# Matmul tiling of the attention-value, compression and gated-output accumulators, gate-vector accumulation, and the hand-tuned issue tables

A Trainium2 kernel in Tile, reviewed for correctness before it was run.

## The reference

~~~python
import jax, jax.numpy as jnp
from jax import lax
import numpy as np
D_MODEL = 1024
BATCH = 1
SEQ = 256
DEPTH = 2
N_MIXERS = 2
HEAD_DIM = 64
N_HEADS = D_MODEL // HEAD_DIM
N_KV = 4
GQA = N_HEADS // N_KV
ROT_DIM = HEAD_DIM // 4
ROPE_THETA = 500000.0
NORM_EPS = 1e-6
Q_W = N_HEADS * HEAD_DIM
KV_W = N_KV * HEAD_DIM
CMP_LEN = 32
CMP_STRIDE = 16
CMP_HID = 4 * HEAD_DIM
SEL_BLOCK = 64
SEL_COUNT = 8
WINDOW = 256
NSA_Q_BLOCK = 32
NSA_IN = 2 * Q_W + 6 * KV_W + 3 * N_HEADS
MOBA_BLOCK = 256
MOBA_TOPK = 3
MOBA_Q_BLOCK = 8
MOBA_IN = 2 * Q_W + 2 * KV_W
N_A = (DEPTH + 1) // 2
N_B = DEPTH // 2
kernel_name = "nsa_moba_hybrid_adaln_trunk"
def rms_norm(x, g):
    xf = x.astype(jnp.float32)
    y = xf * lax.rsqrt(jnp.mean(xf * xf, axis=-1, keepdims=True) + NORM_EPS)
    return (y * g.astype(jnp.float32)).astype(x.dtype)
def rope_tables(pos):
    inv_freq = ROPE_THETA ** (-jnp.arange(0, ROT_DIM, 2, dtype=jnp.float32) / ROT_DIM)
    ang = pos.astype(jnp.float32)[..., None] * inv_freq
    return jnp.cos(ang), jnp.sin(ang)
def partial_rope(x, cos, sin):
    half = ROT_DIM // 2
    c = cos[:, :, None, :].astype(x.dtype)
    s = sin[:, :, None, :].astype(x.dtype)
    x1, x2, rest = x[..., :half], x[..., half:ROT_DIM], x[..., ROT_DIM:]
    return jnp.concatenate([x1 * c - x2 * s, x2 * c + x1 * s, rest], axis=-1)
def masked_softmax(s, mask):
    s = jnp.where(mask, s.astype(jnp.float32), -jnp.inf)
    m = jnp.max(s, axis=-1, keepdims=True)
    e = jnp.exp(s - jnp.where(jnp.isfinite(m), m, 0.0))
    return e / jnp.maximum(jnp.sum(e, axis=-1, keepdims=True), 1e-30)
def split_cols(a, widths):
    return jnp.split(a, np.cumsum(widths)[:-1].tolist(), axis=-1)
def cmp_to_sel_weights(n_cmp, n_sel):
    cs = np.arange(n_cmp)[:, None] * CMP_STRIDE
    ss = np.arange(n_sel)[None, :] * SEL_BLOCK
    shared = np.clip(np.minimum(cs + CMP_LEN, ss + SEL_BLOCK) - np.maximum(cs, ss), 0, None)
    return jnp.asarray(shared / CMP_LEN, dtype=jnp.float32)
def nsa_mixer(h, cos, sin, positions, w_in, w_out, q_g, k_g, cmp_pe, cmp_w1, cmp_b1, cmp_w2, gate_b):
    B, S, _ = h.shape
    q, kc, vc, ks, vs, kw, vw, gl, z = split_cols(h @ w_in, [Q_W] + [KV_W] * 6 + [3 * N_HEADS, Q_W])
    q = partial_rope(rms_norm(q.reshape(B, S, N_HEADS, HEAD_DIM), q_g), cos, sin)
    q = q.reshape(B, S, N_KV, GQA, HEAD_DIM)
    gates = jax.nn.sigmoid(gl + gate_b).reshape(B, S, N_KV, GQA, 3)
    scale = HEAD_DIM ** -0.5
    n_cmp = (S - CMP_LEN) // CMP_STRIDE + 1
    blk_idx = np.arange(n_cmp)[:, None] * CMP_STRIDE + np.arange(CMP_LEN)[None, :]
    cmp_end = blk_idx[:, -1]
    def compress(t, i):
        blocks = t.reshape(B, S, N_KV, HEAD_DIM)[:, blk_idx] + cmp_pe[i][None, None, :, None, :]
        flat = blocks.transpose(0, 1, 3, 2, 4).reshape(B, n_cmp, N_KV, CMP_LEN * HEAD_DIM)
        return jax.nn.gelu(flat @ cmp_w1[i] + cmp_b1[i]) @ cmp_w2[i]
    cos_c, sin_c = rope_tables(positions[:, cmp_end])
    k_cmp = partial_rope(rms_norm(compress(kc, 0), k_g[0]), cos_c, sin_c)
    v_cmp = compress(vc, 1)
    cmp_end_j = jnp.asarray(cmp_end, dtype=jnp.int32)
    n_sel = S // SEL_BLOCK
    k_sel = min(SEL_COUNT, n_sel)
    sel_w = cmp_to_sel_weights(n_cmp, n_sel)
    ks = partial_rope(rms_norm(ks.reshape(B, S, N_KV, HEAD_DIM), k_g[1]), cos, sin)
    ks_blk = ks.reshape(B, n_sel, SEL_BLOCK, N_KV, HEAD_DIM).transpose(0, 3, 1, 2, 4)
    vs_blk = vs.reshape(B, n_sel, SEL_BLOCK, N_KV, HEAD_DIM).transpose(0, 3, 1, 2, 4)
    pad = ((0, 0), (WINDOW, 0), (0, 0), (0, 0))
    kw_pad = jnp.pad(partial_rope(rms_norm(kw.reshape(B, S, N_KV, HEAD_DIM), k_g[2]), cos, sin), pad)
    vw_pad = jnp.pad(vw.reshape(B, S, N_KV, HEAD_DIM), pad)
    b_i = jnp.arange(B)[:, None, None, None]
    g_i = jnp.arange(N_KV)[None, None, :, None]
    sel_blocks = jnp.arange(n_sel)
    C = NSA_Q_BLOCK
    def q_block(ci):
        t0 = ci * C
        t = t0 + jnp.arange(C)
        qc = lax.dynamic_slice_in_dim(q, t0, C, axis=1)
        gc = lax.dynamic_slice_in_dim(gates, t0, C, axis=1)
        m_cmp = (cmp_end_j[None, :] <= t[:, None])[None, :, None, None, :]
        p_cmp = masked_softmax(jnp.einsum('bcgrd,bngd->bcgrn', qc, k_cmp) * scale, m_cmp)
        o_cmp = jnp.einsum('bcgrn,bngd->bcgrd', p_cmp.astype(v_cmp.dtype), v_cmp)
        imp = jnp.einsum('bcgrn,nj->bcgj', p_cmp, sel_w)
        cur = (t // SEL_BLOCK)[:, None]
        valid = sel_blocks[None, :] <= cur
        forced = (sel_blocks[None, :] == 0) | (sel_blocks[None, :] == cur) | (sel_blocks[None, :] == cur - 1)
        score = jnp.where(forced[None, :, None, :], jnp.inf,
                          jnp.where(valid[None, :, None, :], imp, -jnp.inf))
        _, sel = lax.top_k(score, k_sel)
        kg_sel = ks_blk[b_i, g_i, sel].reshape(B, C, N_KV, k_sel * SEL_BLOCK, HEAD_DIM)
        vg_sel = vs_blk[b_i, g_i, sel].reshape(B, C, N_KV, k_sel * SEL_BLOCK, HEAD_DIM)
        kpos = (sel[..., None] * SEL_BLOCK + jnp.arange(SEL_BLOCK)).reshape(B, C, N_KV, 1, k_sel * SEL_BLOCK)
        m_slc = kpos <= t[None, :, None, None, None]
        p_slc = masked_softmax(jnp.einsum('bcgrd,bcgnd->bcgrn', qc, kg_sel) * scale, m_slc)
        o_slc = jnp.einsum('bcgrn,bcgnd->bcgrd', p_slc.astype(vg_sel.dtype), vg_sel)
        kwc = lax.dynamic_slice_in_dim(kw_pad, t0, C + WINDOW, axis=1)
        vwc = lax.dynamic_slice_in_dim(vw_pad, t0, C + WINDOW, axis=1)
        kp = t0 - WINDOW + jnp.arange(C + WINDOW)
        dist = t[:, None] - kp[None, :]
        m_win = ((dist >= 0) & (dist < WINDOW) & (kp[None, :] >= 0))[None, :, None, None, :]
        p_win = masked_softmax(jnp.einsum('bcgrd,bkgd->bcgrk', qc, kwc) * scale, m_win)
        o_win = jnp.einsum('bcgrk,bkgd->bcgrd', p_win.astype(vwc.dtype), vwc)
        return gc[..., 0:1] * o_cmp + gc[..., 1:2] * o_slc + gc[..., 2:3] * o_win
    o = lax.map(q_block, jnp.arange(S // C))
    o = jnp.moveaxis(o, 0, 1).reshape(B, S, Q_W)
    return (o * jax.nn.silu(z)) @ w_out
def moba_mixer(h, cos, sin, w_in, w_out, q_g, k_g):
    B, S, _ = h.shape
    q, k, v, z = split_cols(h @ w_in, [Q_W, KV_W, KV_W, Q_W])
    q = partial_rope(rms_norm(q.reshape(B, S, N_HEADS, HEAD_DIM), q_g), cos, sin)
    q = q.reshape(B, S, N_KV, GQA, HEAD_DIM)
    k = partial_rope(rms_norm(k.reshape(B, S, N_KV, HEAD_DIM), k_g), cos, sin)
    v = v.reshape(B, S, N_KV, HEAD_DIM)
    scale = HEAD_DIM ** -0.5
    n_blk = -(-S // MOBA_BLOCK)
    pad = ((0, 0), (0, n_blk * MOBA_BLOCK - S), (0, 0), (0, 0))
    k_pad = jnp.pad(k, pad)
    v_pad = jnp.pad(v, pad)
    k_blk = k_pad.reshape(B, n_blk, MOBA_BLOCK, N_KV, HEAD_DIM)
    k_mean = jnp.mean(k_blk.astype(jnp.float32), axis=2).astype(k.dtype)
    k_blk_t = k_blk.transpose(0, 3, 1, 2, 4)
    v_blk_t = v_pad.reshape(B, n_blk, MOBA_BLOCK, N_KV, HEAD_DIM).transpose(0, 3, 1, 2, 4)
    k_top = min(MOBA_TOPK, n_blk - 1)
    b_i = jnp.arange(B)[:, None, None, None, None]
    g_i = jnp.arange(N_KV)[None, None, :, None, None]
    blk = jnp.arange(n_blk)
    C = MOBA_Q_BLOCK
    def q_block(ci):
        t0 = ci * C
        t = t0 + jnp.arange(C)
        qc = lax.dynamic_slice_in_dim(q, t0, C, axis=1)
        own = t0 // MOBA_BLOCK
        bstart = own * MOBA_BLOCK
        k_own = lax.dynamic_slice_in_dim(k_pad, bstart, MOBA_BLOCK, axis=1)
        v_own = lax.dynamic_slice_in_dim(v_pad, bstart, MOBA_BLOCK, axis=1)
        kpos = bstart + jnp.arange(MOBA_BLOCK)
        m_own = jnp.broadcast_to((kpos[None, :] <= t[:, None])[None, :, None, None, :],
                                 (B, C, N_KV, GQA, MOBA_BLOCK))
        s_own = jnp.einsum('bcgrd,bkgd->bcgrk', qc, k_own) * scale
        if k_top > 0:
            s_gate = jnp.einsum('bcgrd,bjgd->bcgrj', qc, k_mean).astype(jnp.float32)
            s_gate = jnp.where(blk < own, s_gate, -jnp.inf)
            _, sel = lax.top_k(s_gate, k_top)
            kg = k_blk_t[b_i, g_i, sel]
            vg = v_blk_t[b_i, g_i, sel].reshape(B, C, N_KV, GQA, k_top * MOBA_BLOCK, HEAD_DIM)
            s_past = jnp.einsum('bcgrd,bcgrkld->bcgrkl', qc, kg).reshape(B, C, N_KV, GQA, k_top * MOBA_BLOCK) * scale
            m_past = jnp.broadcast_to((sel < own)[..., None],
                                      (B, C, N_KV, GQA, k_top, MOBA_BLOCK)).reshape(B, C, N_KV, GQA, k_top * MOBA_BLOCK)
            p = masked_softmax(jnp.concatenate([s_past, s_own], axis=-1),
                               jnp.concatenate([m_past, m_own], axis=-1)).astype(v.dtype)
            n_past = k_top * MOBA_BLOCK
            return (jnp.einsum('bcgrn,bcgrnd->bcgrd', p[..., :n_past], vg)
                    + jnp.einsum('bcgrk,bkgd->bcgrd', p[..., n_past:], v_own))
        p = masked_softmax(s_own, m_own).astype(v.dtype)
        return jnp.einsum('bcgrk,bkgd->bcgrd', p, v_own)
    o = lax.map(q_block, jnp.arange(S // C))
    o = jnp.moveaxis(o, 0, 1).reshape(B, S, Q_W)
    return (o * jax.nn.silu(z)) @ w_out
def setup_inputs(seed: int = 0) -> dict:
    key = jax.random.key(seed)
    ks = jax.random.split(key, 20)
    D = D_MODEL
    def nrm(k, shape, s):
        return jax.random.normal(k, shape, jnp.float32) * s
    x = nrm(ks[0], (BATCH, SEQ, D), 1.0)
    c = nrm(ks[1], (BATCH, D), 1.0)
    offset = jax.random.randint(ks[2], (BATCH, 1), 0, 4096, dtype=jnp.int32)
    positions = offset + jnp.arange(SEQ, dtype=jnp.int32)[None, :]
    return {
        "x": x,
        "c": c,
        "positions": positions,
        "norm_g": 1.0 + nrm(ks[3], (DEPTH, D), 0.02),
        "ada_w": nrm(ks[4], (DEPTH, D, 3 * D), 0.5 * D ** -0.5),
        "ada_b": nrm(ks[5], (DEPTH, 3 * D), 0.02),
        "nsa_w_in": nrm(ks[6], (N_A, D, NSA_IN), D ** -0.5),
        "nsa_w_out": nrm(ks[7], (N_A, Q_W, D), Q_W ** -0.5),
        "nsa_q_norm": 1.0 + nrm(ks[8], (N_A, HEAD_DIM), 0.02),
        "nsa_k_norm": 1.0 + nrm(ks[9], (N_A, 3, HEAD_DIM), 0.02),
        "nsa_cmp_pe": nrm(ks[10], (N_A, 2, CMP_LEN, HEAD_DIM), 0.1),
        "nsa_cmp_w1": nrm(ks[11], (N_A, 2, CMP_LEN * HEAD_DIM, CMP_HID), (CMP_LEN * HEAD_DIM) ** -0.5),
        "nsa_cmp_b1": nrm(ks[12], (N_A, 2, CMP_HID), 0.02),
        "nsa_cmp_w2": nrm(ks[13], (N_A, 2, CMP_HID, HEAD_DIM), CMP_HID ** -0.5),
        "nsa_gate_b": nrm(ks[14], (N_A, 3 * N_HEADS), 0.1),
        "moba_w_in": nrm(ks[15], (N_B, D, MOBA_IN), D ** -0.5),
        "moba_w_out": nrm(ks[16], (N_B, Q_W, D), Q_W ** -0.5),
        "moba_q_norm": 1.0 + nrm(ks[17], (N_B, HEAD_DIM), 0.02),
        "moba_k_norm": 1.0 + nrm(ks[18], (N_B, HEAD_DIM), 0.02),
    }
def reference(x, c, positions, norm_g, ada_w, ada_b, nsa_w_in, nsa_w_out, nsa_q_norm, nsa_k_norm,
              nsa_cmp_pe, nsa_cmp_w1, nsa_cmp_b1, nsa_cmp_w2, nsa_gate_b,
              moba_w_in, moba_w_out, moba_q_norm, moba_k_norm):
    cos, sin = rope_tables(positions)
    cond = jax.nn.silu(c)
    for i in range(DEPTH):
        shift, scale, gate = jnp.split(cond @ ada_w[i] + ada_b[i], 3, axis=-1)
        h = rms_norm(x, norm_g[i]) * (1 + scale[:, None, :]) + shift[:, None, :]
        j = i // N_MIXERS
        if i % N_MIXERS == 0:
            y = nsa_mixer(h, cos, sin, positions, nsa_w_in[j], nsa_w_out[j], nsa_q_norm[j], nsa_k_norm[j],
                          nsa_cmp_pe[j], nsa_cmp_w1[j], nsa_cmp_b1[j], nsa_cmp_w2[j], nsa_gate_b[j])
        else:
            y = moba_mixer(h, cos, sin, moba_w_in[j], moba_w_out[j], moba_q_norm[j], moba_k_norm[j])
        x = x + gate[:, None, :] * y
    return x
_drawn_inputs = setup_inputs
def setup_inputs(seed=0):
    import zlib
    import numpy as np
    out = dict(_drawn_inputs(seed))
    spreads = {}
    factors = {'norm_g': 8.0,
     'ada_b': 5.996,
     'nsa_q_norm': 8.0,
     'nsa_k_norm': 8.0,
     'nsa_cmp_pe': 8.0,
     'nsa_cmp_b1': 8.0,
     'nsa_gate_b': 8.0,
     'moba_q_norm': 8.0,
     'moba_k_norm': 8.0}
    for name, (base, spread) in spreads.items():
        noise = np.random.default_rng([zlib.crc32(name.encode()), seed]).standard_normal(out[name].shape)
        drawn = base * np.exp(spread * noise) if base else spread * noise
        out[name] = __import__('jax').numpy.asarray(drawn.astype(out[name].dtype))
    for name, factor in factors.items():
        out[name] = (out[name] * factor).astype(out[name].dtype)
    return out
~~~

## The kernel before

This version failed with a data race:

~~~text
PsumBankConflict: PSUM bank conflict (core 0): PE WRITE(ps_3_207) and the earlier PE WRITE(ps_3_207) both use PSUM bank 3, partitions 0-31, and nothing orders them: the earlier instruction is PE instruction #720 and engine PE is only synchronized with PE instructions through #707. PSUM collision: two Tensor Engine matmuls from different row tiles (stationary operands at SBUF partitions 0 and 32, tiling mode 32x128) write the same PSUM bank quadrant (partitions 0-127 and 0-127) without ordering. The PE array runs different row tiles of one tiling mode concurrently; on trn2 this is NRT error 1004 (PSUM_COLLISION) at 4 or more fp32 columns per matmul and silently wrong sums at 1-2 columns. Order the two with a semaphore wait, or put them on different banks. (neuron-cc's scheduler fences such pairs, in a pass concourse does not run; Tile serializes the accesses to each PSUM bank.)
Prior Instruction I-1486 :  PE Matmult wait:S[Activation_49]>=126 out=[dt.float32@ps_3_207_set:[[512, 128], [1, 256]]] in=[dt.float32@pcT_1_1465_set:[[256, 32], [1, 256]], dt.float32@Vbd_132_set:[[256, 32], [1, 128]]] start_tensor_calc=True stop_tensor_calc=False tile_size=(32, 128) tile_position=(0, 0) 
Current Instruction I-1487 :  PE Matmult out=[dt.float32@ps_3_207_set+256:[[512, 128], [1, 256]]] in=[dt.float32@pcT_1_1465_set+8192:[[256, 32], [1, 256]], dt.float32@Vbd_132_set+8192:[[256, 32], [1, 128]]] start_tensor_calc=False stop_tensor_calc=False tile_size=(32, 128) tile_position=(32, 0) 
~~~

Parts that the change does not touch are left out, as marked.

~~~python
from contextlib import ExitStack, contextmanager, nullcontext
import concourse.bass as bass
import concourse.tile as tile
from concourse import mybir
from concourse._compat import with_exitstack
from concourse.masks import make_identity
from concourse.tensor_handle import PSumTensorHandle, SBTensorHandle
F32 = mybir.dt.float32
F32R = mybir.dt.float32r
BF16 = mybir.dt.bfloat16
I32 = mybir.dt.int32
AF = mybir.ActivationFunctionType
OP = mybir.AluOpType
AX = mybir.AxisListType
P = 128
S = 256
D = 1024
HEADS = 16
KVH = 4
HD = 64
EPS = 1e-6
MASKED = -2e38
INV_FREQ = [float(500000.0 ** (-j / 8.0)) for j in range(8)]
TWO_PI = (6.28125, 0.0019350051879882812, 3.019916050062982e-07)
ROUND = 12582912.0
SIN = [1.0, -1 / 6, 1 / 120, -1 / 5040, 1 / 362880, -1 / 39916800, 1 / 6227020800]
COS = [1.0, -1 / 2, 1 / 24, -1 / 720, 1 / 40320, -1 / 3628800, 1 / 479001600, -1 / 87178291200]
ROW_C, ROW_G, ROW_ADA, ROW_B1, ROW_PE, ROWS = 0, 8, 24, 72, 76, 108
TICK = 10240 / 3
DEEP = 2e4
TILED, LATER, PAUSE, SWITCH = -0.5, 0, 93.0, 440.0
SHORT_ROWS, SMALL, BEHIND, EARLY_RATE = 1.1, 7e4, 5500.0, 348.0
ISSUE, FIRST_BYTE, RATE, LANDED = 450.0, 1500.0, 315.0, 700.0
LATER_BY = [
    (109, 110, -64), (255, 255, 155), (307, 310, -51), (316, 317, -56), (330, 330, 298), (350, 350, 26),
    (404, 404, -523), (418, 418, -148), (458, 458, 188), (564, 564, 165), (575, 575, 105), (581, 582, 328),
    (590, 591, 340), (592, 593, 157), (642, 642, 137), (656, 657, -300), (670, 670, -135), (769, 769, -427),
    (773, 773, -171), (796, 796, -102), (826, 826, -43), (853, 856, -25), (880, 880, 210), (883, 884, -96),
    (886, 886, -96), (999, 999, -31), (1001, 1003, -92), (1004, 1005, -26), (1020, 1020, -107), (1027, 1027, 99),
    (1030, 1031, 164), (1042, 1042, -53), (1046, 1046, 311), (1085, 1085, -83), (1090, 1090, 40), (1112, 1116, -127),
    (1118, 1120, -96), (1122, 1125, -108), (1129, 1129, -284), (1268, 1268, -48), (1270, 1270, -191),
    (1294, 1294, -82), (1295, 1298, -309), (1301, 1302, -136), (1418, 1423, -294), (1823, 1826, -396),
    (1835, 1835, 117), (1848, 1848, 80), (1850, 1850, 121), (1865, 1865, 132), (1870, 1870, 104), (1917, 1917, 72),
    (1963, 1964, 313), (1970, 1970, -194), (1972, 1972, -191), (1989, 1989, 241), (2002, 2002, 64), (2014, 2014, 133),
    (2016, 2016, 149), (2083, 2083, 241), (2274, 2274, -138), (2279, 2279, -44), (2295, 2295, 224), (2479, 2479, 324),
]
SHIFT = {i: d for a, b, d in LATER_BY for i in range(a, b + 1)}
HOLD = {
    120: 16500, 167: 22100, 305: 52600, 312: 37600, 383: 32300, 385: 34800, 390: 48600, 395: 51100, 499: 79600,
    503: 79600, 951: 114700, 1239: 173400, 1371: 179400, 1543: 193600, 1558: 197000, 1625: 208400, 1715: 225000,
    1717: 227500, 1746: 205600, 2238: 273000,
}
class Tag:
    def __init__(self, name, pool, n, bufs, dtype, space):
        self.name, self.pool, self.n, self.bufs, self.dtype, self.space = name, pool, n, bufs, dtype, space
        self.tiles, self.slots = [], {}
        self.free = [(0.0, k) for k in range(bufs)]
        self.next = 0
class Plan:
    SEEN = {"T": 197.0, "A": 162.0, "V": 148.0, "G": 200.0, "S": 200.0}
    AHEAD = 250.0
    START = {"T": 1500.0, "A": 790.0, "V": 1500.0, "G": 5800.0, "S": 190.0}
    def __init__(self, nc):
        self.nc = nc
        self.engines = {"T": nc.tensor, "A": nc.scalar, "V": nc.vector, "G": nc.gpsimd, "S": nc.sync}
        self.ops, self.tags, self.tiles, self.history, self.masks = [], {}, {}, {}, {}
        self.level, self.open, self.count = 0, None, 0
        for e in self.engines:
            setattr(self, e, Proxy(self, e))
    def tag(self, name, pool, n, bufs, dtype=F32, space=bass.MemoryType.SB):
        self.tags[name] = Tag(name, pool, n, bufs, dtype, space)
    def tile(self, tag, *dims):
        t = self.tags[tag]
# ... lines 74 to 79 left out
        assert size <= t.n, (tag, dims)
        self.tiles[name] = {"tag": t, "place": len(t.tiles), "left": 0, "slot": None, "end": 0.0}
        t.tiles.append(name)
        ap = handle.ap()[:, :size]
        if len(dims) > 1:
            letters = "abcdef"[:len(dims)]
            ap = ap.rearrange(f"p ({' '.join(letters)}) -> p {' '.join(letters)}", **dict(zip(letters, dims)))
        return ap
# ... lines 88 to 99 left out
    def _new(self, engine):
        op = {"id": len(self.ops), "engine": engine, "calls": [], "deps": set(), "needs": set(), "cost": 0.0,
              "level": self.level, "end": None, "columns": 0.0}
        self.ops.append(op)
        return op
    def _mask(self, ap):
        key = (ap.offset, ap.ap, ap.tensor.name)
        if key not in self.masks:
            (row, rows), *free = ap.ap
            p0, off = divmod(ap.offset, row) if row else (0, ap.offset)
            m = 1
            for step, n in free:
# ... lines 112 to 119 left out
    def _touch(self, op, ap, write):
        name = ap.tensor.name
        if name in self.tiles:
            op["needs"].add(name)
        p0, p1, m = self._mask(ap)
        psum = str(ap.space).endswith(bass.MemoryType.PSUM)
# ... lines 126 to 129 left out
        for entry in seen:
            other, w, q0, q1, k = entry
            hit = other != op["id"] and (write or w) and q0 < p1 and p0 < q1 and k & m
            if hit:
                op["deps"].add(other)
# ... lines 135 to 208 left out
    def issue(self, opening=()):
# ... lines 210 to 212 left out
        for op in ops:
            op["wait"] = len(op["deps"])
            for d in op["deps"]:
                after[d].append(op["id"])
# ... lines 217 to 251 left out
        for op in ops:
            op["at"], op["key"] = HOLD.get(op["id"], 0.0), op["id"] + SHIFT.get(op["id"], 0)
            if not op["wait"]:
                ready[op["engine"]].append(op)
        done = 0
        while done < len(ops):
# ... lines 258 to 350 left out
            for a in after[op["id"]]:
                b = ops[a]
                b["at"] = max(b["at"], end if e == b["engine"] == "T" else seen)
                b["wait"] -= 1
                if not b["wait"]:
                    ready[b["engine"]].append(b)
            for method, args, kw in op["calls"]:
# ... lines 358 to 361 left out
    def _real(self, a):
# ... lines 363 to 366 left out
        if k not in tag.slots:
            pool = tag.pool() if callable(tag.pool) else tag.pool
            tag.slots[k] = pool.tile([P, tag.n], tag.dtype, name=f"{tag.name}_{k}", tag=f"{tag.name}_{k}", bufs=1)
# ... lines 370 to 400 left out
):
    nc = tc.nc
    ctx.enter_context(tc.manual_schedule())
    const = ctx.enter_context(tc.tile_pool(name="const", bufs=1))
    work = ctx.enter_context(tc.tile_pool(name="work", bufs=1))
    psum = ctx.enter_context(tc.tile_pool(name="psum", bufs=1, space=bass.MemoryType.PSUM))
    plan = Plan(nc)
    T, A, V, G, Q = plan.T, plan.A, plan.V, plan.G, plan.S
    tile_of = plan.tile
    FIRST_OF_ALL, URGENT, CHAIN, FILL = -2, -1, 0, 1
    early = {"ctx": tc.tile_pool(name="early", bufs=1)}
    early["pool"] = early["ctx"].__enter__()
    late = {}
    def open_late():
        early["ctx"].__exit__(None, None, None)
        late["pool"] = ctx.enter_context(tc.tile_pool(name="attn", bufs=1))
    KP = 2
    W1_HOME = ("p", "zT")
    SPINS = 8
    START = [("s", 2, 2), ("k", 1), ("s", 4, 2), ("k", 2), ("s", 6, 2), ("k", 3)]
# ... lines 421 to 437 left out
    ATTN = {"qg": (1024, 5, F32R), "zT": (512, 4, F32), "p": (512, 6, F32),
# ... lines 439 to 445 left out
    R = tile_of("y", P)[:ROWS - 8]
    RC = tile_of("rot", P)[0:8]
    ROWV = tile_of("y", 432)[0:1]
    PR = tile_of("rs2", 2, P)[0:2]
    X = const.tile([P, 2, D], F32, name="X")
    NB = tile_of("gate", 6, HD)
    GBIAS = const.tile([P, 48], F32, name="GBIAS")
# ... lines 453 to 468 left out
    identF = const.tile([P, P], F32, name="identF")
    make_identity(nc, identF)
    condz = const.tile([P, 8, 32], F32, name="condz")
    nc.gpsimd.memset(condz, 0.0)
    invf = const.tile([P, 8], F32, name="invf")
    for j in range(8):
        nc.gpsimd.memset(invf[:, j:j + 1], INV_FREQ[j])
    selP = const.tile([P, 2], F32, name="selP")
# ... lines 477 to 479 left out
    selC = const.tile([P, 2, KVH, 16], F32, name="selC")
# ... lines 481 to 487 left out
    causal = const.tile([P, 3 * P], BF16, name="causal")
    nc.gpsimd.memset(causal, 0.0)
    keep(causal[:, P:2 * P], [[-1, P]], 0)
    maskC = const.tile([P, 2, 16], F32, name="maskC")
# ... lines 492 to 494 left out
    ones = const.tile([P, P], F32, name="ones")
    nc.gpsimd.memset(ones, 1.0)
    identR = const.tile([P, P], F32R, name="identR")
    V.tensor_copy(identR, identF)
    emask = const.tile([P, 2], F32, name="emask")
    V.tensor_reduce(emask, identF.rearrange("p (j e n) -> p e j n", e=2, n=16), axis=AX.XY, op=OP.add)
    RT = const.tile([P, ROWS], F32, name="RT")
# ... lines 502 to 506 left out
    sg = const.tile([P, 8], F32, name="sg")
# ... lines 508 to 569 left out
    def parts_of(t, into=None):
# ... lines 571 to 575 left out
        return hi, lo
    def ada_piece(l, kk, c0, n, tag="raw"):
        step = 1024 // n
        return load(bass.AP(tensor=ada_w.tensor, offset=ada_w.offset + (l * D + kk * P) * 3 * D + c0,
                            ap=[[3 * D, P], [P * 3 * D, step], [1, n]]), tag)
    def ada_rows(l, cs, n, loaded=None):
        acc = tile_of("ps", 512)
        step = min(1024 // n, 4)
        level = plan.level if loaded else FILL
        for kk in range(8):
            if kk % step == 0:
                w = loaded[kk // step] if loaded else [ada_piece(l, kk, c0, n) for c0 in cs]
            run = max(step, 2) if n > P else 4
            if kk % run == run - 1:
                with plan.at(level), plan.group():
                    for k in range(kk - run + 1, kk + 1):
                        for s in range(2):
                            j = s * 2 + k % 2
                            T.matmul(acc[32 * j:32 * j + 32, :n], condz[:, k, :], w[s][:, k % step, :],
                                     start=(k < 2), stop=(k >= 6), tile_position=(0, 32 * j))
            if kk % step == step - 1 and kk < 7:
                yield
        g = tile_of("row", n)
# ... lines 599 to 603 left out
    AB = {l: const.tile([P, 2, 8], F32, name=f"AB{l}") for l in range(2)}
    def ada_ss(l, k0, nk, loaded=None):
        g = yield from ada_rows(l, (k0 * P, D + k0 * P), nk * P, loaded)
        t = tile_of("ps", 512)
        with plan.group():
            for q in range(nk):
                if l:
                    T.transpose(t[:, q * P:(q + 1) * P], g[:, q * P:(q + 1) * P], identF)
                else:
                    T.matmul(t[:, 2 * q:2 * q + 2], g[:, q * P:(q + 1) * P], selP, start=True, stop=True)
        if l:
            tv = tile_of("ss", nk, 2)
            V.tensor_reduce(tv, t[:, 0:nk * P].rearrange("p (q s h z) -> p q s h z", q=nk, s=2, h=2)[:, :, :, :, 0],
                            axis=AX.X, op=OP.add)
        else:
            tv = t[:, 0:2 * nk].rearrange("p (q s) -> p q s", s=2)
        b = ROW_ADA + 24 * l + k0
        a_, b_ = AB[l][:, 0, k0:k0 + nk], AB[l][:, 1, k0:k0 + nk]
        if nk == 1:
            V.tensor_scalar(a_, tv[:, :, 1], RT1[:, b + 8:b + 9], RT[:, ROW_G + 8 * l + k0:ROW_G + 8 * l + k0 + 1],
                            op0=OP.add, op1=OP.mult)
            V.tensor_add(b_, tv[:, :, 0], RT[:, b:b + nk])
            return
        V.tensor_add(a_, tv[:, :, 1], RT[:, b + 8:b + 8 + nk])
        V.scalar_tensor_tensor(a_, a_, 1.0, RT[:, ROW_G + 8 * l + k0:ROW_G + 8 * l + k0 + nk], op0=OP.add, op1=OP.mult)
        V.tensor_add(b_, tv[:, :, 0], RT[:, b:b + nk])
    def ada_all():
        acc = tile_of("ps", 512)
        for kk in range(8):
            w = [ada_piece(1, kk, c0, D)[:, 0] for c0 in (0, D)]
            with plan.at(FILL), plan.group():
                for s in range(2):
                    for h in range(2):
                        j = 2 * s + h
                        T.matmul(acc[32 * j:32 * j + 32], condz[:, kk], w[s][:, 512 * h:512 * h + 512],
                                 start=(kk == 0), stop=(kk == 7), tile_position=(0, 32 * j))
            if kk < 7:
                yield
        g = tile_of("row", 512)
        A.copy(g, acc)
        t = tile_of("ps", 512)
        with plan.group():
            for q in range(4):
                T.transpose(t[:, q * P:(q + 1) * P], g[:, q * P:(q + 1) * P], identF)
        tv = t.rearrange("p (q s h z) -> p s h q z", q=4, s=2, h=2)[:, :, :, :, 0]
        a_, b_ = (AB[1][:, s].rearrange("p (h q) -> p h q", h=2) for s in range(2))
        def rt(at):
            return RT[:, at:at + 8].rearrange("p (h q) -> p h q", h=2)
        V.tensor_add(a_, tv[:, 1], rt(ROW_ADA + 32))
        V.scalar_tensor_tensor(a_, a_, 1.0, rt(ROW_G + 8), op0=OP.add, op1=OP.mult)
        V.tensor_add(b_, tv[:, 0], rt(ROW_ADA + 24))
    gates_of = {}
    def ada_gate(l):
        gate = gates_of[l] = tile_of("gate", D)
        bias = bass.AP(tensor=ada_b.tensor, offset=ada_b.offset + l * 3 * D + 2 * D, ap=[[D, 1], [1, D]])
        G.memset(gate, 0.0)
        Q.dma_start(gate[0:1], bias)
        for kk in range(8):
            w = ada_piece(l, kk, 2 * D, D)[:, 0, :]
            with plan.at(FILL):
                V.scalar_tensor_tensor(gate, w, condz[:, kk, 0:1], gate, op0=OP.mult, op1=OP.add)
            yield
        for s in range(2):
            t = tile_of("ps", 512)
            with plan.at(FILL):
                T.matmul(t, ones, gate[:, s * 512:(s + 1) * 512], start=True, stop=True)
                A.copy(gate[:, s * 512:(s + 1) * 512], t)
    side = []
    def beside(n=1):
        for _ in range(n):
            while side and next(side[0], side) is side:
                side.pop(0)
    def at_once(steps):
        for _ in steps:
            pass
    HT = const.tile([P, 2, 8, S], F32R, name="HT")
    def h_parts(hv, k0, nk, t0, nt):
        sl = (slice(k0, k0 + nk), slice(t0, t0 + nt))
        hi, lo = HT[:, 0, sl[0], sl[1]], HT[:, 1, sl[0], sl[1]]
        A.copy(hi, hv)
        V.tensor_sub(lo, hv, hi.bitcast(F32))
    def affine(dst, src, l, kt, eng):
        a_, b_ = AB[l][:, 0, kt:kt + 1], AB[l][:, 1, kt:kt + 1]
        if eng is A:
            A.activation(dst, src, AF.Identity, bias=b_, scale=a_)
        else:
            V.tensor_scalar(dst, src, a_, b_, op0=OP.mult, op1=OP.add)
    def x_scaled(m):
        xs = tile_of("n_in", D)
# ... lines 693 to 695 left out
        return xs
    def product(acc, kp, m, w, lhs, first=True):
        hi, lo = w
        n = hi.shape[2]
        for k in range(KP):
            kt = KP * kp + k
            with plan.at(FILL):
                for i, (a, b) in enumerate(((0, hi), (0, lo), (1, hi))):
                    T.matmul(acc[:, :n], lhs(a, kt, m), b[:, k, :],
                             start=(first and kt == 0 and i == 0), stop=(kt == 7 and i == 2), skip_group_check=True)
    def of_h(a, kt, m):
        return HT[:, a, kt, m * P:(m + 1) * P]
# ... lines 708 to 710 left out
    EVEN = [(0, 0), (0, 1), (1, 0), (1, 1), (2, 0), (2, 1), (3, 0), (3, 1)]
    M0_FIRST = [(0, 0), (1, 0), (2, 0), (0, 1), (1, 1), (2, 1), (3, 0), (3, 1)]
    M0_LAST = [(0, 0), (0, 1), (1, 0), (2, 0), (3, 0), (1, 1), (2, 1), (3, 1)]
    def chunk(w, cols, done, lhs=of_h, order=EVEN, spread=0, have=()):
        accs = [tile_of("acc", 512) for _ in range(2)]
        seen, count = dict(have), [0, 0]
        for kp, m in order:
            if kp not in seen:
                seen[kp] = parts_of(piece(w, kp, *cols))
                beside(spread)
# ... lines 721 to 724 left out
    def z_blocks(w, c0, out, home="acc"):
        accs = [tile_of(home, 2, S) for _ in range(2)]
        for kp in range(4):
            parts = parts_of(piece(w, kp, (c0, 512)))
            for k in range(KP):
                kt = KP * kp + k
                for b in range(4):
                    cols = slice(b * P, (b + 1) * P)
                    with plan.at(FILL):
                        for i, (a, part) in enumerate(((0, 0), (0, 1), (1, 0))):
                            T.matmul(accs[b // 2][:, b % 2], parts[part][:, k, cols], HT[:, a, kt, :],
                                     start=(kt == 0 and i == 0 and b % 2 == 0), stop=(kt == 7 and i == 2),
                                     skip_group_check=True)
            if kp < 3:
                yield
        for acc in accs:
            t, zT = tile_of("y", 2, S), tile_of("zT", 2, S)
            A.activation(t, acc, AF.Tanh, scale=0.5)
            V.scalar_tensor_tensor(zT, t, 1.0, acc, op0=OP.add, op1=OP.mult)
            out += [zT[:, 0], zT[:, 1]]
    def raw_part(dst, n):
# ... lines 746 to 748 left out
    def make_k(raw_k, kinds, kt_view, offs):
        n = len(kinds)
        src = raw_k.rearrange("p c m (g d) -> p (c m g) d", d=HD)
        y = tile_of("n_out", 8 * n, HD)
# ... lines 753 to 784 left out
    def scores(q, kt, g, k0, n, need):
        s = tile_of("ps", 2, 256)
        with plan.group(need):
            for e in range(2):
                T.matmul(s[:, e, 0:n], q[e], kt[:, 0, g, k0:k0 + n], start=(e == 0), stop=False)
                T.matmul(s[:, e, 0:n], q[e], kt[:, 1, g, k0:k0 + n], start=False, stop=(e == 1))
        return s
    def top(dst, src):
        V.tensor_reduce(dst, src, axis=AX.X, op=OP.max, negate=True)
    def masked_top(dst, src, neg, at):
        mask = causal[:, P - at:P - at + src.shape[-1]]
        V.tensor_tensor_reduce(dst, src, mask, -1.0, 3.0e38, op0=OP.add, op1=OP.min, accum_out=neg)
    def exps(dst, bias, total):
        A.activation(dst, dst, AF.Exp, bias=bias, scale=-1.0, accum_out=total)
    def inverse(sm):
        V.tensor_scalar_max(sm, sm, 1e-30)
        V.reciprocal(sm, sm)
    def p_transposed(block):
        pT = []
        for e in range(2):
            t = tile_of("ps", 512)
            with plan.group():
                for j in range(3):
                    T.transpose(t[:, j * P:(j + 1) * P], block(e, j), identF)
            s = tile_of("pT", 384)
            A.copy(s, t[:, 0:384])
            pT.append(s)
        return pT
    def values(o, parts, first, last=True):
        with nullcontext() if plan.open else plan.group():
            for n, (v, pT) in enumerate(parts):
                for j in range(4):
                    T.matmul(o[32 * j:32 * j + 32, 0:S], v[0][:, j % 2 * 32:j % 2 * 32 + 32], pT[j // 2][:, 0:S],
                             start=(first and n == 0), stop=False, tile_position=(0, 32 * j),
                             skip_group_check=not first)
                for j in range(4):
                    T.matmul(o[32 * j:32 * j + 32, P:S], v[1][:, j % 2 * 32:j % 2 * 32 + 32], pT[j // 2][:, S:S + P],
                             start=False, stop=(last and n == len(parts) - 1), tile_position=(0, 32 * j),
                             skip_group_check=not first)
    GT = {}
    def gated(i, o, zT):
        t = tile_of("g", S)
        V.scalar_tensor_tensor(t, zT, 0.5, o[:, :S], op0=OP.mult, op1=OP.mult)
        if i % 2 == 0:
            pair = tile_of("qg", 2, 2, S)
            GT[i], GT[i + 1] = pair[:, 0], pair[:, 1]
        A.copy(GT[i][:, 0, :], t)
        V.tensor_sub(GT[i][:, 1, :], t, GT[i][:, 0, :].bitcast(F32))
    def x_update(l, m, sl, acc):
        t = tile_of("y", sl.stop - sl.start)
        V.tensor_mul(t, acc, gates_of[l][:, sl])
        V.tensor_add(X[:, m, sl], X[:, m, sl], t)
    loaded, kv_w = {}, {}
    TABLES = 0
    R_AFTER = 0
    def load_stage(what, k0, nk=range(4)):
        if what == "s":
            n = nk * P
            loaded[k0] = [[ada_piece(0, kk, c0, n, "early") for c0 in (k0 * P, D + k0 * P)]
                          for kk in range(0, 8, 1024 // n)]
        else:
            for ci in nk:
                kv_w.setdefault(k0, []).append(piece(w_in, k0, FIRST[ci], tag="early"))
    FIRST = ((1024, 512), (1536, 512), (2048, 512), (0, 256))
# ... lines 849 to 872 left out
    RT1 = const.tile([P, ROW_ADA + 16], F32, name="RT1")
    for m in range(2):
# ... lines 875 to 879 left out
        for q in range(2):
            sl = slice(512 * q, 512 * q + 512)
            t = tile_of("ps", 4, P)
            with plan.at(FILL if q else URGENT):
                if q:
                    A.activation(xm[:, sl], X[:, m, sl], AF.Copy, scale=r)
                else:
                    V.tensor_scalar_mul(xm[:, sl], X[:, m, sl], r)
# ... lines 888 to 890 left out
            evac.append((xT[q][:, 1 - q:, m * P:(m + 1) * P], t[:, 1 - q:]))
            if not q:
                first_t.append(t)
        if m == R_AFTER:
# ... lines 895 to 899 left out
    KTA = const.tile([P, 2, KVH, 528], F32R, name="KTA")
    VA = const.tile([P, 2, 2, 256], F32, name="VA")
    def tables():
        t = tile_of("ps", 512)
        T.matmul(t[:, 0:432], ones[0:1, :], ROWV, start=True, stop=True)
        V.tensor_copy(NB.rearrange("p a b -> p (a b)"), t[:, 0:384])
        V.tensor_copy(GBIAS, t[:, 384:432])
# ... lines 907 to 909 left out
        posf = const.tile([P, 2], F32, name="posf")
        V.tensor_copy(posf, t[:, 0:2])
        rot = const.tile([P, 7, 2, 8], F32, name="rot")
# ... lines 913 to 928 left out
        TCS = const.tile([P, 2, 32], F32, name="TCS")
# ... lines 930 to 940 left out
        NBc = const.tile([64, HD], F32, name="NBc")
        G.tensor_copy(NBc, NB[0:64, 1, :])
        TC = const.tile([P, 3, 2, HD], F32, name="TC")
        TR = const.tile([P, 6, 2, 16], F32, name="TR")
        TS = const.tile([P, 6, 2, 16], F32, name="TS")
# ... lines 946 to 962 left out
    for k in range(2):
# ... lines 964 to 979 left out
        a, b = lead_w[k]
        w = [(p, sl) for p, cuts in ((parts_2d(a, (0, 512) if not k else (0,), known), (0, 512, 1024)), (parts_2d(b, (0,)), (0, 512, 768)))
             for sl in (slice(c0, c1) for c0, c1 in zip(cuts, cuts[1:]))]
        for m in range(2):
            for ci, ((hi, lo), sl) in enumerate(w):
                acc = kv_acc[ci][m]
                with plan.at(FILL):
                    for i, (half, part) in enumerate(((0, hi), (0, lo), (1, hi))):
                        T.matmul(acc, HT[:, half, k, m * P:(m + 1) * P], part[:, sl],
                                 start=(k == 0 and i == 0 and (ci < 3 or m == 0)), stop=False, skip_group_check=True)
    for at, (what, k0, *rest) in enumerate(START):
        load_stage(what, k0, *rest)
# ... lines 992 to 1011 left out
    KC = [[tile_of("zT", KVH, 2 * HD) for m in range(2)] for kv in range(2)]
    for ci in (1, 2, 0):
        for m in range(2):
            acc = kv_acc[ci][m]
            if ci == 0:
                for kv in range(2):
                    src = acc[:, 256 * kv:256 * kv + 256].rearrange("p (g d) -> p g d", d=HD)
                    A.copy(KC[kv][m].rearrange("p g (a d) -> p g a d", a=2),
                           src[:, :, None, :].to_broadcast([P, KVH, 2, HD]))
            else:
# ... lines 1022 to 1026 left out
    FLAT = [[tile_of("p", 8, KVH, 16) for kh in range(2)] for kv in range(2)]
    for kv in range(2):
        for kh in range(2):
            at = ROW_PE + 16 * kv + 8 * kh
            V.tensor_copy(FLAT[kv][kh][:, :, :, 15], RT[:, at:at + 8][:, :, None].to_broadcast([P, 8, KVH]))
    for kv in range(2):
        for m in range(2):
            t = tile_of("ps", 512)
            with plan.group():
                for g in range(KVH):
                    T.transpose(t[:, g * P:(g + 1) * P], KC[kv][m][:, g, :], identF)
            tv = t.rearrange("p (g u r e) -> p e r g u", g=KVH, r=8, e=2)
            for e in range(2):
                ps = slice(64 * e, 64 * e + 64)
                for kh in range(2):
                    u0, n0 = (0, 8 * m) if kh == 0 else ((1, 0) if m == 0 else (0, 7))
                    nu = 15 - n0 if n0 else 8 - u0
                    to, of = FLAT[kv][kh][ps, :, :, n0:n0 + nu], tv[ps, e, :, :, u0:u0 + nu]
                    A.copy(to, of) if FLAT_A(m, e, kh) else V.tensor_copy(to, of)
    def cmp_steps(hid):
        for kq in range(4):
            w1 = [[load(bass.AP(tensor=nsa_cmp_w1.tensor, offset=nsa_cmp_w1.offset + (kv * 2048 + kq * 512 + k * P) * 256,
                                ap=[[256, P], [P * 256, 2], [1, 256]]), W1_HOME[k // 2]) for kv in range(2)] for k in (0, 2)]
            with plan.at(FILL), plan.group():
                for k in range(4):
                    for j in range(4):
                        kv, half = divmod(j, 2)
                        flat = FLAT[kv][kq // 2][:, 4 * (kq % 2) + k].rearrange("p g n -> p (g n)")
                        T.matmul(hid[32 * j:32 * j + 32, 0:256], flat[:, 32 * half:32 * half + 32], w1[k // 2][kv][:, k % 2, :],
                                 start=(kq == 0 and k == 0), stop=(kq == 3 and k == 3), tile_position=(0, 32 * j))
            if kq < 3:
                yield
    hid = tile_of("ps", 512)
    side += [cmp_steps(hid), ada_all(), ada_gate(0)]
    QT = qt_tiles()
    gates = const.tile([P, 2, HEADS, 3], F32, name="gates")
    def q_and_gates(m, acc):
        A.copy(raw_q[:, m, 256:512], acc[:, 0:256])
        gl = tile_of("tiny", HEADS, 3)
        glf = gl.rearrange("p h i -> p (h i)")
        V.tensor_add(glf, acc[:, 256:304], GBIAS)
        A.activation(glf, glf, AF.Tanh, scale=0.5)
        V.tensor_scalar(gates[:, m, :, 0:2], gl[:, :, 0:3:2], 0.5, 0.5, op0=OP.mult, op1=OP.add)
        V.tensor_scalar(gates[:, m, :, 2], gl[:, :, 1], 0.5, 0.5, op0=OP.mult, op1=OP.add)
    chunk(w_in, ((256, 256), (2560, 48)), q_and_gates, spread=1)
    make_q(raw_q, 0, QT, 0)
    hidS = tile_of("g", 256)
    A.copy(hidS, hid[:, 0:256])
    hidT = tile_of("ps", 2, 2, 64)
    with plan.group():
        for cc in range(2):
            T.transpose(hidT[:, cc].rearrange("p v n -> p (v n)"), hidS[:, cc * P:(cc + 1) * P], identF)
    u = tile_of("pcT", 2, 2, 64)
    w2 = tile_of("pc", 2, 2, HD)
    Q.dma_start(w2, nsa_cmp_w2[0].rearrange("v (c p) d -> p v c d", p=P))
# ... lines 1082 to 1087 left out
    V.tensor_mul(s1, uf, uf)
    V.tensor_scalar(s1, s1, 0.044715, 1.0, op0=OP.mult, op1=OP.add)
    V.tensor_mul(s1, s1, uf)
    A.activation(s1, s1, AF.Tanh, scale=0.7978845608028654)
    V.tensor_scalar(s1, s1, 0.5, 0.5, op0=OP.mult, op1=OP.add)
    V.tensor_mul(uf, uf, s1)
    cmp_ps = tile_of("ps", 512)
# ... lines 1095 to 1100 left out
    kcm = const.tile([64, 96], F32, name="kcm")
    V.tensor_copy(kcm, cmp_ps[0:64, 0:96])
    TCc = const.tile([64, HD], F32, name="TCc")
    TSc = const.tile([64, 16], F32, name="TSc")
# ... lines 1105 to 1108 left out
    kcy = const.tile([64, 1, HD], F32, name="kcy")
    norm_rope(kcm[:, None, 0:64], 1, 1, TCc[:, None, :], TSc[:, None, :], kcy)
    kcs = tile_of("n_parts", 1, 2, 2, HD)[0:64]
    both = kcy[:, :, None, :].to_broadcast([64, 1, 2, HD])
    V.tensor_copy(kcs[:, :, 0], both)
    V.tensor_sub(kcs[:, :, 1], both, kcs[:, :, 0].bitcast(F32))
    tk = tile_of("ps", 512)
    with plan.group():
# ... lines 1117 to 1121 left out
    Vbd = const.tile([P, 2, P], F32, name="Vbd")
    for hf in range(2):
        for cc in range(2):
            uv = tile_of("pc", 2, 4, 16)
            V.tensor_copy(uv, u[:, cc, 1, 32 * hf:32 * hf + 32].rearrange("p (g n) -> p g n", g=2)[:, :, None, :]
                          .to_broadcast([P, 2, 4, 16]))
            T.matmul(vb[:, hf * HD:(hf + 1) * HD], uv.rearrange("p g r n -> p (g r n)"), w2[:, 1, cc, :],
                     start=(cc == 0), stop=(cc == 1))
        V.tensor_mul(Vbd[:, hf].rearrange("p (e d) -> p e d", e=2),
                     vb[:, None, hf * HD:(hf + 1) * HD].to_broadcast([P, 2, HD]),
                     emask[:, :, None].to_broadcast([P, 2, HD]))
    raw_q = tile_of("n_in", 2, 512)
# ... lines 1134 to 1138 left out
    z_later = z_blocks(w_in, 3120, zT)
    pcT, ov = {}, {}
    def compressed(hf):
        s = tile_of("ps", 2, 8, 2, 16)
        pc = tile_of("pc", 2, 8, 16)
        with plan.group(pc):
            for m in range(2):
                for h in range(8):
                    g = 2 * hf + h // 4
                    T.matmul(s[:, m, h], QT[g][:, h % 4, m * P:(m + 1) * P], KTA[:, :, g, 512:528],
                             start=(m == 0 and h == 0), stop=(m == 1 and h == 7))
        neg, sm = tile_of("tiny", 2, 8), tile_of("tiny", 2, 8)
        V.tensor_add(pc, s[:, :, :, 1], maskC[:, :, None, :].to_broadcast([P, 2, 8, 16]))
# ... lines 1152 to 1155 left out
        A.activation(pc, pc, AF.Exp)
        V.tensor_reduce(sm, pc, axis=AX.X, op=OP.add)
        inverse(sm)
        V.tensor_mul(sm, sm, gates[:, :, 8 * hf:8 * hf + 8, 0])
        V.tensor_mul(pc, pc, sm[:, :, :, None].to_broadcast([P, 2, 8, 16]))
        t = tile_of("ps", 512)
        with plan.group():
            for m in range(2):
                T.transpose(t[:, m * P:(m + 1) * P], pc[:, m].rearrange("p h n -> p (h n)"), identF)
        pcT[hf] = tile_of("pcT", S)
        A.copy(pcT[hf], t[:, 0:S])
    def pair_a(i):
        g, hf, j_ = i // 2, i // 4, i % 4
        ps = []
        neg, sm = tile_of("tiny", 2, 2, 2), tile_of("tiny", 2, 2, 2)
# ... lines 1171 to 1183 left out
            ps.append(p)
        smf = sm.rearrange("p m e r -> p (m e r)")
        V.reciprocal(smf, smf)
        for m in range(2):
            V.scalar_tensor_tensor(sm[:, m], sm[:, m], 1e30, gates[:, m, 2 * i:2 * i + 2, 1:3], op0=OP.min, op1=OP.mult)
        V.tensor_mul(ps[0], ps[0], sm[:, 0, :, :, None].to_broadcast([P, 2, 2, P]))
        for r in (1, 0):
            p = ps[2 - r]
            for e in range(2):
                V.tensor_scalar_mul(p[:, e, 0], p[:, e, 0], sm[:, 1, e, r:r + 1])
        p0, p1 = ps[0], (ps[2], ps[1])
        pT = []
        for r in (1, 0):
            def block(e, b):
                if b == 0:
                    return p0[:, e, r]
                k = (b - 1) if r == 1 else (2 - b)
                return p1[r][:, e, 0, k * P:(k + 1) * P]
            pT.insert(0, p_transposed(block))
        if j_ % 2 == 0:
            with plan.group():
                both = tile_of("ps", 2, S)
                for j in range(j_, j_ + 2):
                    ov[hf, j] = both[:, j - j_]
                    T.matmul(ov[hf, j], Vbd[32 * j:32 * j + 32, hf], pcT[hf][32 * j:32 * j + 32],
                             start=(j == j_), stop=False, tile_position=(32 * j, 0), skip_group_check=True)
        o = ov[hf, j_]
        vs = slice(g * HD, (g + 1) * HD)
        values(o, [([VA[:, m, 1 - r, vs] for m in range(2)], pT[r]) for r in (1, 0)], False)
        gated(i, o, zT[i])
    for i in range(8):
        if i % 4 == 0:
            compressed(i // 4)
        pair_a(i)
        next(z_later, None)
        beside(3 if i < 6 else 1)
    squares = [tile_of("ss", 16) for m in range(2)]
    def x_part(l, m, sl, acc):
        x_update(l, m, sl, acc)
        k = sl.start // 256
        A.activation(tile_of("y", sl.stop - sl.start), X[:, m, sl], AF.Square, accum_out=squares[m][:, k:k + 1])
    def next_h(m):
        ss, xs = squares[m], tile_of("n_in", D)
        V.tensor_add(ss[:, 4:5], ss[:, 0:1], ss[:, 2:3])
        if m in FINE:
            V.tensor_add(ss[:, 4:5], ss[:, 4:5], ss[:, 3:4])
        r = rstd_of(ss[:, 4:5], 1, 1.0 / D)
        hv = tile_of("n_out", 8, P)
        for q in range(4):
            sl = slice(256 * q, 256 * q + 256)
            if q:
                A.activation(xs[:, sl], X[:, m, sl], AF.Copy, scale=r)
            else:
                V.tensor_scalar_mul(xs[:, sl], X[:, m, sl], r)
# ... lines 1238 to 1244 left out
    def out_products(w, done, fine, between=None):
        accs = {}
        for ch in range(2):
            for m in range(2):
                halves = 2 if ch and m in fine else 1
                n = 512 // halves
                accs[m, ch] = [(slice(n * h, n * h + n), tile_of("ps" if ch else "acc", n)) for h in range(halves)]
        ws = {}
        for kps, m in (((0,), 0), ((0,), 1), ((1,), 0), ((1,), 1), ((2, 3), 0), ((2, 3), 1)):
            if kps == (2, 3) and m == 1 and between:
                between()
            for ch in range(2):
                for kp in kps:
                    if (kp, ch) not in ws:
                        ws[kp, ch] = parts_of(piece(w, kp, (512 * ch, 512)))
                for sl, acc in accs[m, ch]:
# ... lines 1261 to 1264 left out
    FINE = (0,)
# ... lines 1266 to 1270 left out
    KTF = KTA.rearrange("p a g k -> p (a g k)")[:, 0:4096].rearrange("p (s k n) -> p s k n", s=4, k=KP)
    KVB = ((1024, 512),)
# ... lines 1273 to 1279 left out
    out_products(w_out, done_a, FINE, first_parts)
    assert not side
    KTB = KTA.rearrange("p a g k -> p (a g k)")[:, 0:2048].rearrange("p (a g k) -> p a g k", a=2, g=KVH)
    VB = VA.rearrange("p m r v -> p (m r v)")[:, 0:512].rearrange("p (m v) -> p m v", m=2)
# ... lines 1284 to 1289 left out
    QT = qt_tiles()
# ... lines 1291 to 1337 left out
_INS = ['x', 'c', 'positions', 'norm_g', 'ada_w', 'ada_b', 'nsa_w_in', 'nsa_w_out', 'nsa_q_norm', 'nsa_k_norm',
        'nsa_cmp_pe', 'nsa_cmp_w1', 'nsa_cmp_b1', 'nsa_cmp_w2', 'nsa_gate_b',
        'moba_w_in', 'moba_w_out', 'moba_q_norm', 'moba_k_norm']
_OUTS = [((1, 256, 1024), 'float32')]
def kernel(**inputs):
# ... lines 1343 to 1349 left out
    for name in _INS:
        a = _np.ascontiguousarray(inputs[name])
        arrays[f"in_{name}_dram"] = a
        args.append(nc.dram_tensor(f"in_{name}_dram", a.shape, _mybir.dt.from_np(a.dtype), kind="ExternalInput").ap())
    for i, (shape, dtype) in enumerate(_OUTS):
        dt = _mybir.dt.from_np(_np.dtype(dtype))
        args.append(nc.dram_tensor(f"out_{i}_dram", shape, dt, kind="ExternalOutput").ap())
# ... lines 1357 to 1361 left out
~~~

## The change

The value products and the compression MLP now run as two 64-column tiles instead of four 32-column tiles. Each head pair's output accumulator gets a PSUM tile of its own, so matmuls from different row tiles land in different banks. The adaLN gate is built by scaling each weight piece on the Scalar engine and adding it into `gate` with an accumulating DMA, which relieves the Vector engine. The per-op tables `LATER_BY` and `HOLD` are emptied because the op numbering changes, leaving the planner's own order.

~~~diff
--- before.py
+++ after.py
@@ -30,27 +30,11 @@
 DEEP = 2e4
 TILED, LATER, PAUSE, SWITCH = -0.5, 0, 93.0, 440.0
 SHORT_ROWS, SMALL, BEHIND, EARLY_RATE = 1.1, 7e4, 5500.0, 348.0
 ISSUE, FIRST_BYTE, RATE, LANDED = 450.0, 1500.0, 315.0, 700.0
-LATER_BY = [
-    (109, 110, -64), (255, 255, 155), (307, 310, -51), (316, 317, -56), (330, 330, 298), (350, 350, 26),
-    (404, 404, -523), (418, 418, -148), (458, 458, 188), (564, 564, 165), (575, 575, 105), (581, 582, 328),
-    (590, 591, 340), (592, 593, 157), (642, 642, 137), (656, 657, -300), (670, 670, -135), (769, 769, -427),
-    (773, 773, -171), (796, 796, -102), (826, 826, -43), (853, 856, -25), (880, 880, 210), (883, 884, -96),
-    (886, 886, -96), (999, 999, -31), (1001, 1003, -92), (1004, 1005, -26), (1020, 1020, -107), (1027, 1027, 99),
-    (1030, 1031, 164), (1042, 1042, -53), (1046, 1046, 311), (1085, 1085, -83), (1090, 1090, 40), (1112, 1116, -127),
-    (1118, 1120, -96), (1122, 1125, -108), (1129, 1129, -284), (1268, 1268, -48), (1270, 1270, -191),
-    (1294, 1294, -82), (1295, 1298, -309), (1301, 1302, -136), (1418, 1423, -294), (1823, 1826, -396),
-    (1835, 1835, 117), (1848, 1848, 80), (1850, 1850, 121), (1865, 1865, 132), (1870, 1870, 104), (1917, 1917, 72),
-    (1963, 1964, 313), (1970, 1970, -194), (1972, 1972, -191), (1989, 1989, 241), (2002, 2002, 64), (2014, 2014, 133),
-    (2016, 2016, 149), (2083, 2083, 241), (2274, 2274, -138), (2279, 2279, -44), (2295, 2295, 224), (2479, 2479, 324),
-]
+LATER_BY = []
 SHIFT = {i: d for a, b, d in LATER_BY for i in range(a, b + 1)}
-HOLD = {
-    120: 16500, 167: 22100, 305: 52600, 312: 37600, 383: 32300, 385: 34800, 390: 48600, 395: 51100, 499: 79600,
-    503: 79600, 951: 114700, 1239: 173400, 1371: 179400, 1543: 193600, 1558: 197000, 1625: 208400, 1715: 225000,
-    1717: 227500, 1746: 205600, 2238: 273000,
-}
+HOLD = {}
 class Tag:
     def __init__(self, name, pool, n, bufs, dtype, space):
         self.name, self.pool, self.n, self.bufs, self.dtype, self.space = name, pool, n, bufs, dtype, space
         self.tiles, self.slots = [], {}
@@ -660,9 +644,10 @@
         Q.dma_start(gate[0:1], bias)
         for kk in range(8):
             w = ada_piece(l, kk, 2 * D, D)[:, 0, :]
             with plan.at(FILL):
-                V.scalar_tensor_tensor(gate, w, condz[:, kk, 0:1], gate, op0=OP.mult, op1=OP.add)
+                A.activation(w, w, AF.Copy, scale=condz[:, kk, 0:1])
+                G.dma_start(gate, w, accum_op=OP.add)
             yield
         for s in range(2):
             t = tile_of("ps", 512)
             with plan.at(FILL):
@@ -809,19 +794,17 @@
             s = tile_of("pT", 384)
             A.copy(s, t[:, 0:384])
             pT.append(s)
         return pT
-    def values(o, parts, first, last=True):
+    def values(o, parts, first):
         with nullcontext() if plan.open else plan.group():
             for n, (v, pT) in enumerate(parts):
-                for j in range(4):
-                    T.matmul(o[32 * j:32 * j + 32, 0:S], v[0][:, j % 2 * 32:j % 2 * 32 + 32], pT[j // 2][:, 0:S],
-                             start=(first and n == 0), stop=False, tile_position=(0, 32 * j),
-                             skip_group_check=not first)
-                for j in range(4):
-                    T.matmul(o[32 * j:32 * j + 32, P:S], v[1][:, j % 2 * 32:j % 2 * 32 + 32], pT[j // 2][:, S:S + P],
-                             start=False, stop=(last and n == len(parts) - 1), tile_position=(0, 32 * j),
-                             skip_group_check=not first)
+                for e in range(2):
+                    T.matmul(o[64 * e:64 * e + 64, 0:S], v[0], pT[e][:, 0:S], start=(first and n == 0), stop=False,
+                             tile_position=(0, 64 * e))
+                for e in range(2):
+                    T.matmul(o[64 * e:64 * e + 64, P:S], v[1], pT[e][:, S:S + P], start=False,
+                             stop=(n == len(parts) - 1), tile_position=(0, 64 * e))
     GT = {}
     def gated(i, o, zT):
         t = tile_of("g", S)
         V.scalar_tensor_tensor(t, zT, 0.5, o[:, :S], op0=OP.mult, op1=OP.mult)
@@ -1048,13 +1031,12 @@
             w1 = [[load(bass.AP(tensor=nsa_cmp_w1.tensor, offset=nsa_cmp_w1.offset + (kv * 2048 + kq * 512 + k * P) * 256,
                                 ap=[[256, P], [P * 256, 2], [1, 256]]), W1_HOME[k // 2]) for kv in range(2)] for k in (0, 2)]
             with plan.at(FILL), plan.group():
                 for k in range(4):
-                    for j in range(4):
-                        kv, half = divmod(j, 2)
-                        flat = FLAT[kv][kq // 2][:, 4 * (kq % 2) + k].rearrange("p g n -> p (g n)")
-                        T.matmul(hid[32 * j:32 * j + 32, 0:256], flat[:, 32 * half:32 * half + 32], w1[k // 2][kv][:, k % 2, :],
-                                 start=(kq == 0 and k == 0), stop=(kq == 3 and k == 3), tile_position=(0, 32 * j))
+                    for kv in range(2):
+                        T.matmul(hid[64 * kv:64 * kv + 64, 0:256],
+                                 FLAT[kv][kq // 2][:, 4 * (kq % 2) + k].rearrange("p g n -> p (g n)"), w1[k // 2][kv][:, k % 2, :],
+                                 start=(kq == 0 and k == 0), stop=(kq == 3 and k == 3), tile_position=(0, 64 * kv))
             if kq < 3:
                 yield
     hid = tile_of("ps", 512)
     side += [cmp_steps(hid), ada_all(), ada_gate(0)]
@@ -1201,13 +1183,12 @@
                 return p1[r][:, e, 0, k * P:(k + 1) * P]
             pT.insert(0, p_transposed(block))
         if j_ % 2 == 0:
             with plan.group():
-                both = tile_of("ps", 2, S)
                 for j in range(j_, j_ + 2):
-                    ov[hf, j] = both[:, j - j_]
-                    T.matmul(ov[hf, j], Vbd[32 * j:32 * j + 32, hf], pcT[hf][32 * j:32 * j + 32],
-                             start=(j == j_), stop=False, tile_position=(32 * j, 0), skip_group_check=True)
+                    ov[hf, j] = tile_of("ps", 512)
+                    T.matmul(ov[hf, j][:, 0:S], Vbd[32 * j:32 * j + 32, hf], pcT[hf][32 * j:32 * j + 32],
+                             start=True, stop=False, tile_position=(32 * j, 0))
         o = ov[hf, j_]
         vs = slice(g * HD, (g + 1) * HD)
         values(o, [([VA[:, m, 1 - r, vs] for m in range(2)], pT[r]) for r in (1, 0)], False)
         gated(i, o, zT[i])
~~~

## The check

The check is the build for the chip, then a run in the instruction-level simulator with its race detector on. The run must end, and the outputs must be finite and agree with the reference within bounds. The ways it can end:

A. it passes
B. a data race: two accesses to the same memory (SBUF, PSUM or DRAM) that nothing orders, a PSUM bank conflict among them
C. a semaphore race: a wait that different increments can meet, or an increment or clear that is not ordered with a wait and can change what the wait sees
D. deadlock or hang: instructions wait on each other for ever, whether the build finds the cycle, the simulator stops, or the run times out
E. NaN or inf turns up in an output or on the way
F. wrong values: finite, but they differ from the reference by more than the check allows
G. a read of memory that was never written or still holds another tile's data, or an access out of bounds
H. the build refuses the kernel: no space, an operand or instruction that the hardware rules do not allow, or a check of the builder such as low-precision accumulation
I. the chip stops the program with an error

## The review, before the run

**The earlier conflict.** Two matmuls at `tile_position=(32 * j, 0)` wrote the halves of one bank, `both`. Each `j` now calls `tile_of("ps", 512)`, which is 2 KiB per partition, a full bank. Both tiles are needed by one group, so they are live together and hold different slots. Row tiles 0 and 32 (or 64 and 96) therefore write different banks. When a slot is reused later, the Vector read in `gated` lies in between, which orders the PE.

**Vbd followed by `values` in one bank.** The Vbd matmul is in 32x128 mode with `start=True` over 128 partitions and 256 columns, so every later column has its bit set. `values(..., False)` uses K=128 and M=64 at `(0, 64 * e)`. That is another tiling mode with a single row tile, so the reported rule about row tiles of one mode does not apply. The two column tiles write disjoint partitions 0-63 and 64-127.

**Group check.** `skip_group_check` is gone, but each bank now holds one group. `scores` and `compressed` already open a group on some columns and close it on others without the flag. `ada_rows` keeps separate groups per quadrant. The stops for e=0 and e=1 together cover the four quadrants that Vbd opened.

**Layout of `values` and `hid`.** The old row was 32*j with operand `pT[j // 2]` and columns `j % 2 * 32`. That equals 64*e with the whole 64-wide `v`. In `cmp_steps`, 32*j was 64*kv + 32*half, and `flat` is 4*16 = 64 columns, so the result is the same.

**PSUM slots.** Across an even/odd pair, one extra `ps` tile is held: ov[j+1], which lives until `gated(i+1)`. `ada_all` also holds its `acc` through about pair 2. That gives three long holders at worst, and ov[j] is freed at `gated(i)`. The old report names `ps_3`, so there are at least four slots. The scores and transposes of pair i+1 are transient, so program order stays feasible.

**Gate accumulation (least trusted).** The order is `G.memset`, the bias DMA into `gate[0:1]`, then eight `G.dma_start(gate, w, accum_op=OP.add)`. Being on one queue does not order accumulating DMAs. The Trainium skill's DMA page says a dependent one must wait for the earlier semaphore. Every transfer names `gate` as its destination, so `_touch` sees write after write and fixes the issue order. The framework then adds semaphore waits for the same hazard. `w` is written in place by `A.activation`, read by the DMA, and its `raw` slot is reloaded only after that read. The final `T.matmul(t, ones, gate...)` is an ordinary read after write.

**Legality.** Accumulate is issued from GpSimd, as the skill requires. Both sides are [128, 1024], and no cast is visible. `AF.Copy` with a per-partition scale is already used on `xm`. The first addend sees zeros or the bias, so nothing unwritten is read.

**Generators.** The yield counts are unchanged at 3, 7 and 8, so `assert not side` sees the same number of steps.

**Empty tables.** `SHIFT.get(op["id"], 0)` and `HOLD.get(op["id"], 0.0)` fall back to defaults. They only move priorities and earliest times. Ops are still released by dependency counts, so a topological order remains. The residual risk is the switch from the early pool to the late pool, whose code is only partly shown.

**Signature.** `values` loses `last`. The visible call does not pass it, but the layer-B call is not shown.

**Numerics.** The gate is still an fp32 sum of eight products. The attention sums keep the same fp32 terms.

Chances: A 0.77, B 0.07, C 0.01, D 0.04, E 0.01, F 0.03, G 0.02, H 0.04, I 0.01.

Forecast: A

## The result

The version passed the check.

## Why

The earlier run decides the first place. It stopped at two matmuls into `ps_3_207`, one at `tile_position=(0, 0)` and one at `tile_position=(32, 0)`. The second output started 256 columns later in the same bank, and nothing ordered the two. Being on one engine was not enough.

The new code calls `ov[hf, j] = tile_of("ps", 512)` inside the loop. A tile of 512 fp32 columns is 2 KiB per partition, a whole bank, and both tiles are live together. So the row tiles 0 and 32, and later 64 and 96, write different banks. When a slot comes back, the read in `gated(i, o, zT[i])` lies between its old and new matmuls. Keeping `both = tile_of("ps", 2, S)` would have kept the reported conflict.

The start flags fit the new tiles. Each Vbd matmul has `start=True` over 128 partitions and 256 columns, and `values(..., False)` then adds inside those columns. The Trainium skill's page "PSUM — Partial Sum Buffer" says a starting matmul clears the written-bits of the whole bank in the quadrants it touches. Two starts in one shared bank would therefore have made the first head pair's later products overwrite its compressed part, giving wrong values. With separate banks, neither start clears the other's bits.

The layout is unchanged by widening the column tiles. The old row `32 * j` took `pT[j // 2]` and the half of `v` at `j % 2 * 32`. The new `o[64 * e:64 * e + 64, 0:S]` takes `pT[e]` and all of `v[0]`, which is the same map. In `cmp_steps`, `32 * j` was 64·kv + 32·half, and `flat` has 4·16 = 64 columns, so `hid` keeps its rows. Exchanging the two halves in either place would have given wrong values without any race report.

The gate sum is now made by `G.dma_start(gate, w, accum_op=OP.add)`, eight times into one destination. The page "DMA: Bandwidth & Descriptors" of the Trainium skill says that another write landing between an accumulate's read and its write of the same bytes is lost, so each must wait for the one before it. In `_touch`, an overlapping pair with a write in it reaches `op["deps"].add(other)`, so the plan cannot issue these out of order. The wait itself is left to the framework, and the waits it emitted are not printed. The pass with the race detector on shows that no unordered pair was reported. A missing wait would have been a race or a lost eighth of the gate.

Emptying the tables leaves `HOLD.get(op["id"], 0.0)` and `SHIFT.get(op["id"], 0)` at their defaults. Each op is still released only when `b["wait"]` reaches zero, so dependencies still rule the order.

The evidence does not settle how much each edit mattered. Five hunks went in together, and none was run alone. The old tables with the new tiles, and the accumulating DMA with the old value products, are not run. The earlier run ended at the conflict, so it says nothing of what came after that point.

## On a chip

The pass shows that the simulator's model found no unordered pair. The skill's PSUM page describes the row-tile collision for tiles of one tiling mode, so the 32-row Vbd matmul followed by the 128-row value products in the same bank rests on the simulator's rule. The skill's TensorE page states that matmuls complete in program order, but that applied to the earlier conflicting pair too, so it is no proof here. No run on a chip is shown.

## The review in hindsight

The forecast was right. The deciding step was counting the bytes of the new tile: "which is 2 KiB per partition, a full bank", together with noting that both tiles are live at once. It also followed the column map and the gate chain through to the written lines.

The count of long PSUM holders holds up on the loops. The four `beside(1)` steps of the `spread=1` chunk finish `cmp_steps` and take one step of `ada_all`. Three steps beside `z_blocks` and three in pair 0 take the other six yields, and the first step of pair 1 finishes it. That is slightly sooner than "through about pair 2".

One step was thinner than it sounded: "The framework then adds semaphore waits for the same hazard". The earlier run had just shown a same-engine pair left without a wait. The sentence was an expectation about DMA, and the result is consistent with it.

## What to carry to other kernels

When small matmuls are packed into row tiles of the PE array, count the bank of each output. Two row tiles of one tiling mode that write the same PSUM bank quadrant need different banks, a wait or an explicit drain between them, even though both run on one engine. After moving accumulators to other banks, check the start flags again, because a start clears the written-bits of the whole bank in the quadrants it touches. When a sum moves into accumulating DMAs, look for a wait between every two that share a destination, and between each of them and any other access of those bytes.
